# A change to a kernel

A Trainium2 kernel in raw Bass. Each change is traced through the code before it is run; then its result is given, and at the end why.

## The inputs

From the reference program:

~~~python
D_MODEL = 1024
BATCH = 1
SEQ = 256
DEPTH = 4
N_MIXERS = 3
EPS = 1e-6
SB_HEAD_DIM = 64
SB_HEADS = D_MODEL // SB_HEAD_DIM
Q_BLOCK = 128
CHUNK = 128
SG_WIDTH = D_MODEL
SG_GROUPS = 8
SG_HEAD_DIM = SG_WIDTH // SG_GROUPS
SSM_GROUP = 16
SSM_GROUPS = D_MODEL // SSM_GROUP
SSM_STATE = 64
DT_MIN = 1e-3
DT_MAX = 1e-1
D_FF = 2816
CONV_K = 3
N_A = (DEPTH + 2) // 3
N_B = (DEPTH + 1) // 3
N_C = DEPTH // 3
DEPTH_2 = 1
HEAD_DIM = 64
ROPE_DIM = HEAD_DIM // 4
ROPE_THETA = 500000.0
NORM_EPS = 1e-6
ATTN_SCALE = HEAD_DIM ** -0.5
NSA_HEADS = 8
NSA_GROUPS = 2
NSA_REP = NSA_HEADS // NSA_GROUPS
CMP_LEN = 32
CMP_STRIDE = 16
CMP_HIDDEN = 256
SEL_BLOCK = 64
SEL_TOPN = 8
WINDOW = 512
WIN_QBLOCK = 128
NSA_QCHUNK = 64
MOBA_HEADS = 8
MOBA_BLOCK = 256
MOBA_TOPK = 3
MOBA_QCHUNK = 16
PAD_MULT = 256
D_FF_2 = ((-(-8 * D_MODEL // 3)) + 255) // 256 * 256
PLE_DIM = 256
IN_COLS = sum(IN_SPLITS)
IN_CUTS = tuple(int(c) for c in np.cumsum(IN_SPLITS)[:-1])
def setup_inputs(seed=0):
    out = dict(first_inputs(seed))
    for name, value in second_inputs(seed + 1).items():
        if name != "x":
            out[name + "_2"] = value
    return out
def setup_inputs(seed=0):
    import zlib
    import numpy as np
    out = dict(_drawn_inputs(seed))
    spreads = {}
    factors = {'sg_norm_g': 2.926,
     'ssm_lam_re': 8.0,
     'ssm_log_dt': 2.749,
     'ssm_b_re': 3.601,
     'ssm_b_im': 3.583,
     'ssm_c_re': 3.63,
     'ssm_c_im': 3.501,
     'ffn_conv_b': 4.392,
     'nsa_q_gain_2': 6.33,
     'nsa_kc_gain_2': 8.0,
     'nsa_ks_gain_2': 8.0,
     'nsa_kw_gain_2': 8.0,
     'nsa_pe_k_2': 8.0,
     'nsa_pe_v_2': 3.957,
     'moba_q_gain_2': 6.347,
     'moba_k_gain_2': 7.138,
     'g_ple_2': 3.645}
    for name, (base, spread) in spreads.items():
        noise = np.random.default_rng([zlib.crc32(name.encode()), seed]).standard_normal(out[name].shape)
        drawn = base * np.exp(spread * noise) if base else spread * noise
        out[name] = __import__('jax').numpy.asarray(drawn.astype(out[name].dtype))
    for name, factor in factors.items():
        out[name] = (out[name] * factor).astype(out[name].dtype)
    return out
~~~

## The kernel

This version passes the check below. Parts that the changes do not touch are left out, as marked.

~~~python
from contextlib import ExitStack
import numpy as np
import concourse.bass as bass
from concourse import mybir
ALU = mybir.AluOpType
ACT_F = mybir.ActivationFunctionType
AX = mybir.AxisListType
F32 = mybir.dt.float32
F32R = mybir.dt.float32r
I32 = mybir.dt.int32
P = 128
T = 256
# ... lines 13 to 22 left out
SEMAPHORE = {name: of for of, names in {
# ... lines 24 to 31 left out
    "norm_dve": ("part", "scaled", "x_norm", "fn", "fn_sum"),
    "rstd_pool": ("rstd", "fn_rstd", "vg_rstd", "turn_rstd", "kc_rstd", "heads_scaled", "rope_pool", "rope_pool2", "rope_pool3", "rope_moba", "rope_nsa"),
# ... lines 34 to 45 left out
    "resid_dve": ("x_half", "x_new"),
    "ple_dve": ("pg_prod", "x_out"),
    "ple_act": ("pj", "pg_sig"),
# ... lines 49 to 56 left out
class Signals:
    def __init__(self):
        self.handle, self.count, self.value, self.final = {}, {}, {}, False
    def up(self, name, *key, by=1):
        of = SEMAPHORE.get(name, name)
        n = self.count.get(of, 0) + by
        self.count[of] = n
        assert self.value.get((name, key), n if self.final else None) == (n if self.final else None), (name, key)
        self.value[name, key] = n
        return self.handle.get(of), by
    def on(self, name, *key):
        return SEMAPHORE.get(name, name), self.value[name, key] if self.final else 0
# ... lines 69 to 71 left out
    def then_inc(self, sem, by):
        return self
NOP = Nop()
class Eng:
    def __init__(self, e, sig):
        self.e, self.sig, self.seen = e, sig, {}
    def wait_ge(self, name, value):
        if self.e is not None and self.seen.get(name, 0) < value:
            self.seen[name] = value
            self.e.wait_ge(self.sig.handle[name], value)
# ... lines 82 to 85 left out
    def activation(self, *a, **k):
        return NOP if self.e is None else self.e.activation(*a, **k)
# ... lines 88 to 91 left out
    def tensor_scalar(self, *a, **k):
        return NOP if self.e is None else self.e.tensor_scalar(*a, **k)
# ... lines 94 to 125 left out
def weight_plan(A):
# ... lines 127 to 141 left out
        up, dn = (A["ffn_w_up"][l], A["ffn_w_down"][l]) if l < 4 else (A["w_ffn_in_2"][0], A["w_ffn_out_2"][0])
# ... lines 143 to 145 left out
                    tile(("up", l, s, blk), rows(up, 0, 8, s * DFF + blk * 256, s * DFF + (blk + 1) * 256), 8, 256)
# ... lines 147 to 162 left out
    def second():
# ... lines 164 to 176 left out
        for i in range(4):
            tile(("proj", "second", i), rows(A["w_out_2"][0], i * 256, 2, 0, D), 2, D)
    def ple():
        tile(("pp",), rows(A["w_ple_proj_2"][0], 0, 2, 0, D), 2, D)
        for c in range(4):
            tile(("pg", c), rows(A["w_ple_gate_2"][0], 0, 8, c * 256, (c + 1) * 256), 8, 256)
    stick("stick0", 0), ffn(0), gating(), ffn(1), s5(), ffn(2), stick("stick1", 1), ffn(3), second(), ffn(4), ple()
# ... lines 184 to 186 left out
class Net:
    def __init__(self, nc, A, out, stack):
        self.nc, self.A, self.out = nc, A, out
        self.sig = Signals()
        self.up, self.on = self.sig.up, self.sig.on
# ... lines 192 to 197 left out
        self.xh = sb("xh", [P, KT, T], F32R)
        self.xl = sb("xl", [P, KT, T], F32R)
        self.oh = sb("oh", [P, KT, T], F32R)
        self.ol = sb("ol", [P, KT, T], F32R)
# ... lines 202 to 213 left out
        self.B = [stack.enter_context(nc.psum_tensor(f"ps{i}", [P, 512], F32)) for i in range(8)]
# ... lines 215 to 222 left out
    def small(self, name, n):
        if name not in self.smalls:
            self.smalls[name] = self.sm[:, self.sm_used:self.sm_used + n]
            self.sm_used += n
            assert self.sm_used <= 640
        return self.smalls[name]
# ... lines 229 to 242 left out
    def cut_hi(self, ac, key, ahead=NHL - 1):
# ... lines 244 to 259 left out
    def cut_lo(self, dv, key, ahead=NHL - 1):
        last = min(self.index[key] + ahead, len(self.plan) - 1)
        while self.lo_done <= last:
            i = self.lo_done
            _, _, k, n = self.plan[i]
            s = slice(0, k * n)
            if i == 0:
                dv.wait_ge(*self.on("hi_first"))
                dv.tensor_tensor(self.wlo[0][:, 0:1024], self.raw[0][:, 0:1024], self.whi[0][:, 0:1024].bitcast(F32),
                                 ALU.subtract).then_inc(*self.up("lo_first"))
                s = slice(1024, 2048)
            dv.wait_ge(*self.on("hi", i))
            dv.tensor_tensor(self.wlo[i % NHL][:, s], self.raw[i % NRAW][:, s], self.whi[i % NHL][:, s].bitcast(F32),
                             ALU.subtract).then_inc(*self.up("lo", i))
            self.lo_done += 1
# ... lines 275 to 282 left out
    def mm3(self, pe, o, ah, al, bh, bl, first, last):
        pe.matmul(o, ah, bh, start=first, stop=False)
        pe.matmul(o, ah, bl, start=False, stop=False)
        return pe.matmul(o, al, bh, start=False, stop=last)
    def feat_major(self, pe, w, m, nk, o, ah, al, k0=0, ol_of=None):
        for k in range(nk):
            if ol_of is not None:
                pe.wait_ge(*self.on("ol", ol_of, k0 + k))
            ins = self.mm3(pe, o, w[0][:, k, m * P:(m + 1) * P], w[1][:, k, m * P:(m + 1) * P], ah[:, k0 + k, :], al[:, k0 + k, :],
                           k == 0, k == nk - 1)
        return ins
    def feat_major_pair(self, pe, w, bank, st):
        for k in range(KT):
            if st in self.RAW and k == 2:
                self.raw_turn_pe(pe, st, 1, 1)
            pe.wait_ge(*self.on("xl", st, k))
            if st == "stick0" and k == 4:
                pe.wait_ge(*self.on("lo", 0))
            for m in range(2):
                o, c = bank[:, m * 256:(m + 1) * 256], slice(m * P, (m + 1) * P)
                pe.matmul(o, w[0][:, k, c], self.xh[:, k, :], start=k == m == 0, stop=False, skip_group_check=True)
                pe.matmul(o, w[0][:, k, c], self.xl[:, k, :], start=False, stop=False, skip_group_check=True)
                ins = pe.matmul(o, w[1][:, k, c], self.xh[:, k, :], start=False, stop=k == KT - 1, skip_group_check=True)
        return ins
    def tok_major(self, pe, w, nk, k0, nK, ah, al, outs, n, xl_of=None):
        for k in range(nk):
            if xl_of is not None:
                pe.wait_ge(*self.on("xl", xl_of, max(k0 + k, 1)))
            for t in range(2):
                for j in range(len(outs[t])):
                    ts = slice(t * P, (t + 1) * P)
                    ins = self.mm3(pe, outs[t][j], ah[:, k0 + k, ts], al[:, k0 + k, ts], w[0][:, k, j * n:(j + 1) * n],
                                   w[1][:, k, j * n:(j + 1) * n], k0 + k == 0, k0 + k == nK - 1)
        return ins
    def into_residual(self, pe, w, k0, key, st, first, final):
        outs = [[self.B[4 + 2 * t + j][:, :] for j in range(2)] for t in range(2)]
        hi, lo = (self.xh, self.xl) if st == "second" else (self.oh, self.ol)
        def part(k, t, j):
            return self.mm3(pe, outs[t][j], hi[:, k0 + k, t * P:(t + 1) * P], lo[:, k0 + k, t * P:(t + 1) * P],
                            w[0][:, k, j * 512:(j + 1) * 512], w[1][:, k, j * 512:(j + 1) * 512], first and k == 0, final and k == 1)
        if final and st in self.RAW_AFTER:
            nxt = self.RAW_AFTER[st]
            for t, j in ((0, 0), (1, 0), (0, 1), (1, 1)):
                if t == j == 1:
                    pe.wait_ge(*self.on("x_new", nxt, 1, 0))
                    for tt in range(2):
                        self.raw_turn_pe(pe, nxt, tt, 0)
# ... lines 330 to 337 left out
                for j in range(2):
                    part(0, t, j)
                    ins = part(1, t, j)
                    if (t, j) != (1, 1):
                        ins.then_inc(*self.up("sum", st, t, j))
            ins.then_inc(*self.up("tile", *key))
            return
        for k in range(2):
            for t in range(2):
                for j in range(2):
                    ins = part(k, t, j)
        ins.then_inc(*self.up("tile", *key))
    def add_residual(self, dv, st, nxt, key):
        if nxt in self.RAW:
            for t, j in ((0, 0), (1, 0), (0, 1), (1, 1)):
                xs, b = self.x[:, t, j * 512:(j + 1) * 512], self.B[4 + 2 * t + j]
                if t == j == 1:
# ... lines 355 to 360 stand in the diff
            for j in range(2):
                xs, b = self.x[:, t, j * 512:(j + 1) * 512], self.B[4 + 2 * t + j]
                if (t, j) == (1, 1):
                    if nxt != "second":
                        self.sums_dve(dv, nxt, 0)
                    self.diag_dve(dv, nxt, 0)
                    dv.wait_ge(*self.on("tile", *key))
                    dv.tensor_tensor(xs[:, 0:256], b[:, 0:256], xs[:, 0:256], ALU.add).then_inc(*self.up("x_half", nxt))
                    dv.tensor_tensor(xs[:, 256:512], b[:, 256:512], xs[:, 256:512], ALU.add).then_inc(*self.up("x_new", nxt, 1, 1))
                else:
                    dv.wait_ge(*self.on("sum", st, t, j))
                    dv.tensor_tensor(xs, b[:, :], xs, ALU.add).then_inc(*self.up("x_new", nxt, t, j))
                    if nxt == "second" and (t, j) == (0, 1):
                        self.final_sums_dve(dv, 0)
        self.rstd(dv, nxt, 1)
    def rstd(self, dv, st, t):
        if st == "second":
# ... lines 378 to 381 left out
    def out_proj_pe(self, pe, st, i, more=()):
# ... lines 383 to 386 left out
        for k in (i,) if st == "second" else (2 * i, 2 * i + 1):
            pe.wait_ge(*self.on("ol", st, k))
# ... lines 389 to 395 left out
        po.wait_ge(*self.on("const", "nones"))
        po.affine_select(out=self.ntri[:, :], in_=self.nones[:, :], compare_op=ALU.is_ge, fill=0.0, base=0,
                         pattern=[[-1, P]], channel_multiplier=1).then_inc(*self.up("const", "ntri"))
        po.memset(self.hpi[:, :], float(np.pi / 2)).then_inc(*self.up("const", "hpi"))
        po.memset(self.mhalf[:, :], -0.5).then_inc(*self.up("const", "mhalf"))
    def setup_sp(self, sp):
        xin = self.A["x"].rearrange("b (t p) d -> p (b t) d", p=P)
        for j in range(2):
            for t in range(2):
                c = slice(j * 512, (j + 1) * 512)
                sp.dma_start(self.x[:, t, c], xin[:, t, c]).then_inc(*self.up(f"x_in{t}{j}", by=16))
        pst = self.ar[:, 0:P]
        sp.dma_start(pst[0:64, :], self.A["norm_g"].rearrange("a b (k p) -> (a b k) p", p=P)).then_inc(*self.up("gains_in", by=16))
    def gains_pe(self, pe):
        pe.wait_ge(*self.on("gains_in"))
        pe.wait_ge(*self.on("const", "ident"))
        pe.transpose(self.B[0][:, 0:64], self.ar[0:64, 0:P], self.ident[0:64, 0:64]).then_inc(*self.up("gains_turned"))
# ... lines 413 to 422 stand in the diff
            b, c = self.raw_at(st, kt)
            ins = pe.transpose(b[:, c + t * P:c + (t + 1) * P], self.x[:, t, kt * P:(kt + 1) * P], self.ident[:, :])
            if t:
                ins.then_inc(*self.up("x_turned", st, kt))
    def raw_high_act(self, ac, st, j):
        for kt in range(4 * j, 4 * j + 4):
            b, c = self.raw_at(st, kt)
            ac.wait_ge(*self.on("x_turned", st, kt | 1))
            ac.activation(self.xh[:, kt, :], b[:, c:c + 256], ACT_F.Copy, scale=self.gcol(self.RAW[st] + kt)).then_inc(*self.up("xh", st, kt))
    def raw_low_dve(self, dv, st, j):
        for kt in range(4 * j, 4 * j + 4):
            b, c = self.raw_at(st, kt)
            dv.wait_ge(*self.on("xh", st, kt | 1))
            dv.scalar_tensor_tensor(self.xl[:, kt, :], b[:, c:c + 256], self.gcol(self.RAW[st] + kt), self.xh[:, kt, :].bitcast(F32),
                                    ALU.mult, ALU.subtract).then_inc(*self.up("xl", st, kt))
    def raw_act(self, ac, st):
        ss = self.small("ss" + st, 5)
        ac.wait_ge(*self.on("gains2" if self.RAW[st] >= 64 else "gains"))
        def squares(t, j):
            c = slice(j * 512, (j + 1) * 512)
            ac.wait_ge(*self.on("x_new", st, t, j))
            ac.activation(self.jk[:, t, c], self.x[:, t, c], ACT_F.Square, accum_out=ss[:, 2 * t + j:2 * t + j + 1]).then_inc(*self.up("squared", st, t, j))
        self.raw_high_act(ac, st, 0)
        squares(0, 0)
        squares(1, 0)
        squares(0, 1)
        self.raw_high_act(ac, st, 1)
        squares(1, 1)
    def raw_sums_dve(self, dv, st):
        ss, rs = self.small("ss" + st, 5), self.small("rs" + st, 6)
        dv.wait_ge(*self.on("squared", st, 1, 1))
        for t in range(2):
            dv.tensor_scalar(rs[:, 2 + t:3 + t], ss[:, 2 * t:2 * t + 1], ss[:, 2 * t + 1:2 * t + 2], D * EPS, ALU.add, ALU.add).then_inc(*self.up("part", st, t))
    def raw_diag_dve(self, dv, st):
        rs, dg = self.small("rs" + st, 6), self.diag(st)
        for t in range(2):
            dv.wait_ge(*self.on("rstd", st, t))
            dv.tensor_scalar(dg[:, t, :], self.ident[:, :], rs[:, t:t + 1], -32.0, ALU.mult, ALU.mult).then_inc(*self.up("scaled", st, t))
    def raw_scale_pe(self, pe, st):
        for t in range(2):
            pe.wait_ge(*self.on("scaled", st, t))
            ins = pe.matmul(self.B[3][:, t * P:(t + 1) * P], self.nones[:, :], self.diag(st)[:, t, :], start=True, stop=True)
        ins.then_inc(*self.up("r_turned", st))
# ... lines 466 to 472 stand in the diff
        banks = self.norm_banks(st)
        n = KT // len(banks)
        return self.B[banks[kt // n]], (kt % n) * 256
    def bank_read(self, st, b):
        if st == "ffn2":
            return (b % 4) // 2, 1 - b // 4
        return ((b - 4) // 2, b % 2) if b >= 4 else None
    def diag(self, st):
        return carve(self.ar, 2048, 2, P) if st == "second" else carve(self.ar, 8192, 2, P)
    def wait_x(self, e, st, t, j, half=False):
        if st == "stick0":
            e.wait_ge(*self.on(f"x_in{t}{j}"))
        elif half:
            e.wait_ge(*self.on("x_half", st))
        else:
            e.wait_ge(*self.on("x_new", st, t, j))
    def norm_act(self, ac, st, gcol, more=None):
        ss = self.small("ss" + st, 5)
        if st == "s5":
            ac.wait_ge(*self.on("s5_e", 3, 1))
        for t in range(2):
            for j in range(2):
                last = t == j == 1
                c = slice(j * 512, 768 if last else (j + 1) * 512)
                self.wait_x(ac, st, t, j, last)
                ac.activation(self.jk[:, t, c], self.x[:, t, c], ACT_F.Square,
                              accum_out=ss[:, 2 * t + j:2 * t + j + 1]).then_inc(*self.up("squared", st, t, j))
        if st == "second":
            self.wait_x(ac, st, 1, 1)
            ac.activation(self.jk[:, 1, 768:1024], self.x[:, 1, 768:1024], ACT_F.Square, accum_out=ss[:, 4:5]).then_inc(*self.up("squared", st, 1, 2))
        if more:
            more()
        self.turned_act(ac, st, gcol)
    def turned_act(self, ac, st, gcol):
# ... lines 507 to 510 left out
        for kt in range(KT):
            b, c = self.turned_at(st, kt)
            ac.wait_ge(*self.on("x_turned", st, kt // n))
            ac.activation(self.xh[:, kt, :], b[:, c:c + 256], ACT_F.Copy, scale=self.gcol(gcol + kt)).then_inc(*self.up("xh", st, kt))
    def sums_dve(self, dv, st, t):
        ss, rs = self.small("ss" + st, 5), self.small("rs" + st, 6)
        if t == 0:
            dv.wait_ge(*self.on("squared", st, 0, 1))
            dv.tensor_scalar(rs[:, 2:3], ss[:, 0:1], ss[:, 1:2], D * EPS, ALU.add, ALU.add).then_inc(*self.up("part", st, 0))
        else:
            xb = self.x[:, 1, 768:1024]
            dv.wait_ge(*self.on("squared", st, 1, 0))
            dv.tensor_scalar(rs[:, 4:5], ss[:, 2:3], D * EPS, None, ALU.add)
# ... lines 524 to 527 left out
            dv.tensor_scalar(rs[:, 3:4], ss[:, 4:5], ss[:, 3:4], rs[:, 4:5], ALU.add, ALU.add).then_inc(*self.up("part", st, 1))
    def diag_dve(self, dv, st, t):
        rs, dg = self.small("rs" + st, 6), self.diag(st)
        dv.wait_ge(*self.on("rstd", st, t))
        if st == "stick0":
            dv.wait_ge(*self.on("const", "ident"))
        dv.tensor_scalar(dg[:, t, :], self.ident[:, :], rs[:, t:t + 1], 32.0, ALU.mult, ALU.mult).then_inc(*self.up("scaled", st, t))
    def rstd_pool(self, po, st):
        rs = self.small("rs" + st, 6)
        for t in range(2):
# ... lines 538 to 540 left out
            po.tensor_tensor(rs[:, t:t + 1], rs[:, 2 + t:3 + t], self.mhalf[:, 0:1], ALU.pow).then_inc(*self.up("rstd", st, t))
    def turned_dve(self, dv, st, gcol):
        n = KT // len(self.norm_banks(st))
        for kt in range(KT):
            b, c = self.turned_at(st, kt)
            dv.wait_ge(*self.on("xh", st, n * (kt // n) + n - 1))
            dv.scalar_tensor_tensor(self.xl[:, kt, :], b[:, c:c + 256], self.gcol(gcol + kt), self.xh[:, kt, :].bitcast(F32),
                                    ALU.mult, ALU.subtract).then_inc(*self.up("xl", st, kt))
    def norm_pe(self, pe, st):
        banks, dg = self.norm_banks(st), self.diag(st)
        n = KT // len(banks)
        if st == "stick0":
            self.gains_pe(pe)
            pe.wait_ge(*self.on("gains"))
        for t in range(2):
            pe.wait_ge(*self.on("scaled", st, t))
            for kt in range(KT):
                b, c = self.turned_at(st, kt)
                read = self.bank_read(st, banks[kt // n]) if st != "stick0" and t == 0 else None
                if read:
                    pe.wait_ge(*self.on("x_new", st, *read))
                ins = pe.matmul(b[:, c + t * P:c + (t + 1) * P], self.x[:, t, kt * P:(kt + 1) * P], dg[:, t, :], start=True, stop=True)
                if t and kt % n == n - 1:
                    ins.then_inc(*self.up("x_turned", st, kt // n))
# ... lines 565 to 577 left out
    def ffn_pe(self, pe, l, hook=None):
        st = f"ffn{l}"
        raw = st in self.RAW
        for blk in range(NB + 2):
            if blk < NB:
                for s in range(2):
                    w = self.tile(pe, "up", l, s, blk)
# ... lines 585 to 594 left out
                    if raw and blk == s == 0:
                        self.raw_turn_pe(pe, st, 0, 1)
                    if blk == s == 0:
                        ins = self.feat_major_pair(pe, w, self.B[0], st)
                    else:
                        for m in range(2):
                            ins = self.feat_major(pe, w, m, 8, self.up_bank(blk, s)[:, m, :], self.xh, self.xl)
# ... lines 602 to 613 left out
    def ffn_act(self, ac, l, hook=None):
        raw = f"ffn{l}" in self.RAW
        for blk in range(NB + 2):
            if blk < NB:
                self.cut_hi(ac, ("up", l, 0, blk))
            if 1 <= blk <= NB:
# ... lines 620 to 632 left out
                ac.activation(self.oh[:, 2 * i:2 * i + 2, :], self.prod_buf(b), ACT_F.Copy).then_inc(*self.up("oh_ffn", l, b))
# ... lines 634 to 640 left out
            if blk < NB and l < 4:
# ... lines 642 to 645 left out
                for s in range(2):
                    ac.wait_ge(*(self.on("up_scaled", l, blk, s) if raw else self.on("tile", "up", l, s, blk)))
                    up = self.up_scaled()[:, 2 * s:2 * s + 2, :] if raw else self.up_bank(blk, s)
                    for m in range(2):
                        ins = ac.activation(c[:, 2 * s + m, :], up[:, m, :], ACT_F.Identity,
                                            scale=self.conv_col(l, blk, 2, s, m), bias=self.conv_col(l, blk, 3, s, m))
# ... lines 652 to 654 left out
    def ffn_dve(self, dv, l, nxt, hook=None):
        st = f"ffn{l}"
        raw = st in self.RAW
        for blk in range(NB + 2):
            if raw and blk == 0:
                self.cut_lo(dv, ("up", l, 1, 0), 0)
                self.raw_sums_dve(dv, st)
# ... lines 662 to 665 left out
            if 1 <= blk <= NB:
# ... lines 667 to 676 left out
                dv.tensor_tensor(self.ol[:, 2 * i:2 * i + 2, :], p, self.oh[:, 2 * i:2 * i + 2, :].bitcast(F32),
# ... lines 678 to 703 left out
        self.add_residual(dv, st, nxt, ("dn", l, NB - 1))
# ... lines 705 to 711 left out
    def stick_out(self, p):
        return self.B[{5: 4, 6: 0, 7: 2}.get(p, 5)]
# ... lines 714 to 717 left out
    def stick_pe(self, pe, st, early=None):
        qT, kT, v, (m_, _, w_) = self.stick_bufs()
        B = self.B
        def qk(s, c):
# ... lines 722 to 727 left out
            else:
                for m in range(2):
                    ins = self.feat_major(pe, w, m, 8, self.qk_bank(s, c)[:, m * 256:(m + 1) * 256], self.xh, self.xl)
            ins.then_inc(*self.up("tile", "qk", st, s, c))
        def vals(blk, s):
# ... lines 733 to 738 left out
            ins = self.tok_major(pe, w, 4, 4 * s, 8, self.xh, self.xl, [[B[6][:, :]], [B[7][:, :]]], 512)
# ... lines 740 to 760 left out
        def values(p):
# ... lines 762 to 768 left out
            elif 1 <= p < 5:
                pe.wait_ge(*self.on("ol", st, p - 1))
# ... lines 771 to 775 left out
        def fill(what, *key):
            if what == "proj":
                more = [("qk_out", st, 3, 1), ("v_act", st, 1), ("v_dve", st, 1), ("ol", st, 5)]
# ... lines 779 to 784 left out
        for n in range(10):
# ... lines 786 to 792 left out
            for f in self.BEFORE.get(n, ()):
# ... lines 794 to 802 left out
    def stick_act(self, ac, st, early=None):
        qT, kT, v, (_, ln_, w_) = self.stick_bufs()
        B = self.B
        def qk(s, c):
# ... lines 807 to 809 left out
            if c == 0:
                ac.activation(qT[:, 2 * s:2 * s + 2, :], bv, ACT_F.Copy, scale=0.125).then_inc(*self.up("qk_out", st, s, c))
# ... lines 812 to 824 left out
        def high(p):
            ac.wait_ge(*self.on("values", st, p))
            ac.activation(self.oh[:, p, :], self.stick_out(p)[:, 0:256], ACT_F.Copy).then_inc(*self.up("oh", st, p))
        qk(0, 0)
        qk(0, 1)
        for n in range(10):
# ... lines 831 to 840 left out
            for f in self.BEFORE.get(n, ()):
# ... lines 842 to 853 left out
    def stick_dve(self, dv, st, nxt, early=None):
        qT, kT, v, (m_, ln_, _) = self.stick_bufs()
        B = self.B
        def low(p):
            dv.wait_ge(*self.on("oh", st, p))
            dv.tensor_tensor(self.ol[:, p, :], self.stick_out(p)[:, 0:256], self.oh[:, p, :].bitcast(F32), ALU.subtract).then_inc(*self.up("ol", st, p))
# ... lines 860 to 872 left out
        for n in range(10):
            if 2 <= n and n != 6:
                low(n - 2)
            for f in self.BEFORE.get(n, ()):
# ... lines 877 to 896 left out
        self.add_residual(dv, st, nxt, ("proj", st, 3))
    def stick_pool(self, po, st, early=None):
# ... lines 899 to 935 left out
        B, cst = self.B, self.cst
# ... lines 937 to 958 left out
        B = self.B
# ... lines 960 to 982 left out
    def gating_pe(self, pe):
        _, vg, _, _, _ = self.gating_bufs()
        B = self.B
        for blk in range(2):
            for s in range(2):
                w = self.tile(pe, "gv", blk, s)
                ins = self.tok_major(pe, w, 4, 4 * s, 8, self.xh, self.xl, [[B[2 * blk][:, :]], [B[2 * blk + 1][:, :]]], 512,
# ... lines 990 to 999 left out
        for s in range(4):
# ... lines 1001 to 1003 left out
            for m in range(2):
                ins = self.feat_major(pe, w, m, 8, B[4 + s % 3][:, m * 256:(m + 1) * 256], self.xh, self.xl)
# ... lines 1006 to 1013 left out
    def gating_act(self, ac):
        uT, vg, _, jk, gb = self.gating_bufs()
        B, ss = self.B, self.small("ssg", 2)
# ... lines 1017 to 1025 left out
        def high(g):
            ac.wait_ge(*self.on("sg_prod", g))
            ac.activation(self.oh[:, g, :], gb[g % 3], ACT_F.Copy).then_inc(*self.up("oh", "gate", g))
# ... lines 1029 to 1042 left out
    def gating_pool(self, po):
        ss, rs = self.small("ssg", 2), self.small("rsg", 2)
        po.wait_ge(*self.on("vg_mean"))
        po.tensor_tensor(rs, ss, self.mhalf[:, 0:2], ALU.pow).then_inc(*self.up("vg_rstd"))
    def gating_dve(self, dv, nxt):
        uT, vg, bB, jk, gb = self.gating_bufs()
        ss, rs = self.small("ssg", 2), self.small("rsg", 2)
# ... lines 1050 to 1058 left out
        def product(g):
# ... lines 1060 to 1062 left out
            if g >= 3:
                dv.wait_ge(*self.on("ol", "gate", g - 3))
# ... lines 1065 to 1070 left out
            dv.wait_ge(*self.on("oh", "gate", g))
            dv.tensor_tensor(self.ol[:, g, :], gbuf, self.oh[:, g, :].bitcast(F32), ALU.subtract).then_inc(*self.up("ol", "gate", g))
        for s in range(4):
            self.cut_lo(dv, ("gu", s))
            if s == 0:
                dv.wait_ge(*self.on("vg_rstd"))
                dv.tensor_scalar(vg[:, 0, :], vg[:, 0, :], rs[:, 0:1], None, ALU.mult)
                dv.tensor_scalar(vg[:, 1, :], vg[:, 1, :], rs[:, 1:2], None, ALU.mult).then_inc(*self.up("vg_scaled"))
# ... lines 1079 to 1084 left out
        self.add_residual(dv, "gate", nxt, ("proj", "gate", 3))
    def s5_views(self):
# ... lines 1087 to 1090 left out
        pr = self.small("s5p", 192)
# ... lines 1092 to 1112 left out
    def s5_masks(self):
        m = self.small("s5m", 8)
        return m[:, 0:2], m[:, 2:4], m[:, 4:6]
    def s5_params_pool(self, po):
# ... lines 1117 to 1124 left out
        po.iota(self.small("s5i", 4).bitcast(I32)[:, 0:1], [[0, 1]], base=0, channel_multiplier=1).then_inc(*self.up("s5_iota"))
# ... lines 1126 to 1217 left out
    def s5_powers_pool(self, po):
# ... lines 1219 to 1226 left out
        po.tensor_tensor(b["DE"], self.small("s5eye", 32).unsqueeze(1).to_broadcast([P, 8, 32]),
# ... lines 1228 to 1245 left out
    def s5_prep_pe(self, pe, l):
# ... lines 1247 to 1254 left out
        def at1(blk):
# ... lines 1256 to 1258 left out
            for j in self.S5_B.get(blk, ()):
# ... lines 1260 to 1293 left out
    def s5_prep_act(self, ac, l):
        k, b = self.s5_views(), self.s5_prep_bufs()
        def at0(blk):
            if blk == 4:
# ... lines 1298 to 1302 left out
                ac.activation(k["cs"], k["t3"], ACT_F.Sin, scale=-1.0, bias=self.hpi[:, 0:1]).then_inc(*self.up("s5_cos"))
        def at1(blk):
            for j in self.S5_B.get(blk + 1, ()):
# ... lines 1306 to 1425 left out
    def s5_pe(self, pe):
        U4, _, R = self.s5_bufs()
        B = self.B
# ... lines 1429 to 1470 left out
        def glu(hf, c, s):
# ... lines 1472 to 1478 left out
            pe.wait_ge(*self.on("ol", "s5", 2 * s + 1))
# ... lines 1480 to 1503 left out
        for hf in range(2):
            glu(hf, 1, 1)
            if hf:
                pe.wait_ge(*self.on("x_new", "ffn2", 1, 0))
# ... lines 1508 to 1535 left out
    def s5_magnitudes(self, ac, j):
# ... lines 1537 to 1541 left out
        ac.activation(mg[:, :, :, 0], par6[:, 0:1].unsqueeze(2).to_broadcast([P, 4, 2]), ACT_F.Copy, scale=0.0).then_inc(*self.up("s5_mag", j))
# ... lines 1543 to 1560 left out
    def s5_act(self, ac):
        _, yT, R = self.s5_bufs()
        B = self.B
        def gelu(n):
            ac.wait_ge(*self.on("y", 2 * n + 1))
            if n:
                ac.wait_ge(*self.on("ol", "s5", n - 1))
            ac.activation(yT, B[2 + n % 2][:, :].rearrange("p (a b) -> p a b", b=256), ACT_F.Gelu_apprx_tanh).then_inc(*self.up("y_gelu", n))
            ac.wait_ge(*self.on("y_gelu", n))
            ac.activation(self.oh[:, 2 * n:2 * n + 2, :], yT, ACT_F.Copy).then_inc(*self.up("oh", "s5", n))
# ... lines 1571 to 1616 left out
        for hf in range(2):
            self.cut_hi(ac, ("glu", hf, 1, 1))
            self.cut_hi(ac, ("glu", hf, 0, 1))
            for t in range(2):
                g = self.ar[:, 4096 + 512 * (2 * hf + t):4608 + 512 * (2 * hf + t)]
                ac.wait_ge(*(self.on("tile", "glu", hf, 1, 1) if t else self.on("glu_first", hf, 1, 1)))
                ac.activation(g, self.glu_bank(hf, 1, t)[:, :], ACT_F.Sigmoid).then_inc(*self.up("glu_gate", hf, t))
# ... lines 1624 to 1634 left out
    def s5_dve(self, dv, nxt):
        U4, yT, R = self.s5_bufs()
        mag4, B = self.s5_views()["mag4"], self.B
# ... lines 1638 to 1668 left out
        def low(n):
            dv.wait_ge(*self.on("oh", "s5", n))
            dv.tensor_tensor(self.ol[:, 2 * n:2 * n + 2, :], yT, self.oh[:, 2 * n:2 * n + 2, :].bitcast(F32),
                             ALU.subtract).then_inc(*self.up("ol", "s5", n))
# ... lines 1673 to 1705 left out
        for hf in range(2):
            self.cut_lo(dv, ("glu", hf, 1, 1))
            self.cut_lo(dv, ("glu", hf, 0, 1), 2 - hf)
            if hf:
                self.raw_low_dve(dv, nxt, 0)
            for t in range(2):
# ... lines 1712 to 1717 left out
                dv.tensor_tensor(xs, xs, g, ALU.add).then_inc(*self.up("x_new", nxt, t, hf))
        self.raw_low_dve(dv, nxt, 1)
    def nsa_views(self):
# ... lines 1721 to 1726 left out
        for name, n in (("iv", 8), ("an", 24), ("sn", 24), ("cs", 24), ("rt", 24), ("pf", 3)):
            v[name] = self.small(name, n)
        v["pi"] = self.small("pi", 3).bitcast(I32)
        return v
    def nsa_prep_pool(self, po):
# ... lines 1732 to 1734 left out
        po.wait_ge(*self.on("x_new", "ffn3", 1, 1))
# ... lines 1736 to 1785 left out
    def nsa_prep_act(self, ac):
        v = self.nsa_views()
        def at(blk):
            if blk == 8:
# ... lines 1790 to 1793 left out
                ac.activation(v["cs"], v["rt"], ACT_F.Sin, scale=-1.0, bias=self.hpi[:, 0:1]).then_inc(*self.up("nsa_cos"))
# ... lines 1795 to 1829 left out
    def final_rstd_pool(self, po):
        rs = self.small("rsf", 4)
        po.wait_ge(*self.on("fn", 1))
        po.tensor_tensor(rs[:, 2:4], rs[:, 0:2], self.mhalf[:, 0:2], ALU.pow).then_inc(*self.up("fn_rstd"))
    def final_sums_dve(self, dv, t):
        st, v = "second", self.nsa_views()
        s2, rs = self.small("sf2", 5), self.small("rs" + st, 6)
# ... lines 1837 to 1839 left out
        for o, lo, hi, j in parts:
# ... lines 1841 to 1843 left out
            if o == 2:
                dv.wait_ge(*self.on("fn_sum", 2))
                dv.tensor_scalar(rs[:, 4:5], s2[:, 2:3], D * EPS * EPS, None, ALU.add).then_inc(*self.up("part", st, 1, 0))
        if t == 0:
            dv.wait_ge(*self.on("fn_sum", 1))
            dv.tensor_scalar(rs[:, 2:3], s2[:, 0:1], s2[:, 1:2], D * EPS * EPS, ALU.add, ALU.add).then_inc(*self.up("part", st, 0))
        else:
            dv.wait_ge(*self.on("fn_sum", 4))
            dv.wait_ge(*self.on("part", st, 1, 0))
            dv.tensor_scalar(rs[:, 3:4], s2[:, 4:5], s2[:, 3:4], rs[:, 4:5], ALU.add, ALU.add).then_inc(*self.up("part", st, 1))
# ... lines 1854 to 1856 left out
    def final_norm_dve(self, dv):
        v, s1, rs = self.nsa_views(), self.small("sssecond", 5), self.small("rsf", 4)
        dv.tensor_scalar(rs[:, 0:1], s1[:, 0:1], s1[:, 1:2], D * EPS, ALU.add, ALU.add)
        dv.tensor_scalar(rs[:, 1:2], s1[:, 2:3], s1[:, 3:4], D * EPS, ALU.add, ALU.add).then_inc(*self.up("fn", 0))
        dv.wait_ge(*self.on("fn", 0))
        dv.tensor_tensor(rs[:, 1:2], rs[:, 1:2], s1[:, 4:5], ALU.add).then_inc(*self.up("fn", 1))
        self.turned_dve(dv, "second", 104)
        dv.wait_ge(*self.on("fn_rstd"))
        dv.tensor_scalar(rs[:, 2:4], rs[:, 2:4], 32.0, None, ALU.mult).then_inc(*self.up("fn", 2))
    def x_norm_dve(self, dv):
        v, rs = self.nsa_views(), self.small("rsf", 4)
        dv.wait_ge(*self.on("fn", 2))
        dv.wait_ge(*self.on("x_turned", "second", 7))
        for t in range(2):
            for c in (0, 512):
                xs = self.x[:, t, c:c + 512]
                ins = dv.scalar_tensor_tensor(xs, xs, rs[:, 2 + t:3 + t], v["FG"][:, c:c + 512], ALU.mult, ALU.mult)
# ... lines 1874 to 1882 left out
    def mix_views(self):
        a, a2 = self.ar, self.ar2
        v = {"QK": carve(a, 0, 2, 28, 64), "VV": carve(a, 3584, 2, 12, 64), "GT": carve(a, 5120, 2, 24),
             "SQ": [carve(a, 5184 + 512 * i, 8, 64) for i in range(3)], "RSQ": carve(a, 6720, 2, 28), "RSC": carve(a, 6784, 4, 256), "RSN": carve(a2, 4608, 4, 192),
             "QT": carve(a2, 0, 14, 256), "KT2": carve(a2, 3584, 2, 2, 256), "kcv": carve(a, 9216, 2, 256),
             "fh": self.oh[:, :, :].rearrange("p a b -> p (a b)"), "fl": self.ol[:, :, :].rearrange("p a b -> p (a b)"),
# ... lines 1889 to 1894 left out
        st = self.small("cmp_st", 48)
        v["mx"], v["sums"], v["rcp"] = st[:, 0:16], st[:, 16:32], st[:, 32:48]
        v["sv"] = [self.small(f"sv{i}", 6) for i in range(6)]
        return v
    def second_pe(self, pe):
        N, V, B = self.nsa_views(), self.mix_views(), self.B
        QK, QT, VV = V["QK"], V["QT"], V["VV"]
        def block(name):
            bk = self.BLOCK_BANKS[name]
            for s in range(2):
# ... lines 1905 to 1910 left out
                self.tok_major(pe, w, 4, 4 * s, 8, self.xh, self.xl, [[B[bk[t]][:, :]] for t in range(2)], 512).then_inc(*self.up("tile", name, s))
        w = self.tile(pe, "kc")
        self.feat_major_pair(pe, w, B[0], "second").then_inc(*self.up("tile", "kc"))
# ... lines 1914 to 1931 left out
        for k in range(KT):
            ins = self.mm3(pe, B[2][0:24, 0:256], w[0][:, k, :], w[1][:, k, :], self.xh[:, k, :], self.xl[:, k, :], k == 0, k == KT - 1)
# ... lines 1934 to 1939 left out
        for i in range(4):
            self.out_proj_pe(pe, "second", i, [("gate_mul", 1, 1)])
# ... lines 1942 to 1954 left out
    def merge_pe(self, pe, w, i, s):
        b = self.B[self.MERGE_BANK[i, s]]
        for n, k in enumerate((0, 1, 2, 3) if i % 2 == 0 else (0, 2, 1, 3)):
            pe.wait_ge(*self.on("ol", "y", 2 + k // 2 if i % 2 == 0 else k % 2))
            kk = 4 + k if i % 2 == 0 else k
            for m in range(2):
                o, c = b[:, m * 256:(m + 1) * 256], slice((2 * s + m) * P, (2 * s + m + 1) * P)
                pe.matmul(o, w[0][:, k, c], self.oh[:, kk, :], start=n == m == 0, stop=False, skip_group_check=True)
                pe.matmul(o, w[0][:, k, c], self.ol[:, kk, :], start=False, stop=False, skip_group_check=True)
                ins = pe.matmul(o, w[1][:, k, c], self.oh[:, kk, :], start=False, stop=n == 3, skip_group_check=True)
        ins.then_inc(*(self.up("tile", "mup", i) if s else self.up("mup_half", i)))
    def y_turn_pe(self, pe, V, p):
        src, bank = V["OA"].rearrange("p t h d -> p t (h d)"), self.B[self.Y_TURN[p][1]]
        for k, kt in enumerate(range(KT)[self.y_tiles(p)]):
            for t in range(2):
                ins = pe.transpose(bank[:, k * 256 + t * P:k * 256 + (t + 1) * P], src[:, t, kt * P:(kt + 1) * P], self.ident[:, :])
        ins.then_inc(*self.up("y_turned", p))
    def y_turn_act(self, ac, p):
        ac.wait_ge(*self.on("y_turned", p))
        ac.activation(self.oh[:, self.y_tiles(p), :], self.B[self.Y_TURN[p][1]][:, :].rearrange("p (a b) -> p a b", b=256),
                      ACT_F.Copy).then_inc(*self.up("oh", "y", p))
    def y_turn_dve(self, dv, p):
        dv.wait_ge(*self.on("oh", "y", p))
        dv.tensor_tensor(self.ol[:, self.y_tiles(p), :], self.B[self.Y_TURN[p][1]][:, :].rearrange("p (a b) -> p a b", b=256),
                         self.oh[:, self.y_tiles(p), :].bitcast(F32), ALU.subtract).then_inc(*self.up("ol", "y", p))
# ... lines 1980 to 1982 left out
    def attend_pe(self, pe, N, V):
        B, QT, VV, side = self.B, V["QT"], V["VV"], self.B[7]
# ... lines 1985 to 2053 left out
        def c_values(t):
            pe.wait_ge(*(self.on("cmp_out", 0) if t else self.on("ol", "y", 3)))
            pe.matmul(side[:, :], V["PC"][:, t, :], N["BD"].rearrange("p a b -> p (a b)"), start=True,
                      stop=True).then_inc(*self.up("c_out", t))
        def compress(c, i):
            w = self.tile(pe, "cmp", c, i)
            pe.wait_ge(*self.on("qt_act", 6))
            for l in range(8):
                o = (c * 16 + 8 * i + l) * 30
                ins = self.mm3(pe, side[0:30, 256 * c:256 * c + 256], V["fh"][:, o:o + 30], V["fl"][:, o:o + 30], w[0][:, l, :], w[1][:, l, :],
                               i == 0 and l == 0, i == 1 and l == 7)
            ins.then_inc(*self.up("tile", "cmp", c, i))
        def gate(i, m):
# ... lines 2067 to 2069 left out
            ins = self.feat_major(pe, self.w_gate, m, 8, B[6][:, m * 256:(m + 1) * 256], self.xh, self.xl)
# ... lines 2071 to 2078 left out
        for n in range(28):
# ... lines 2080 to 2118 left out
            if n in self.Y_SIDE:
                p = self.Y_SIDE[n]
                pe.wait_ge(*self.on("a_norm", {2: 3, 3: 7, 0: 19}[p]))
                pe.wait_ge(*{2: self.on("c_pc"), 3: self.on("ol", "y", 2), 0: self.on("cmp_out", 1)}[p])
# ... lines 2123 to 2125 left out
        pe.wait_ge(*self.on("ol", "y", 0))
# ... lines 2127 to 2129 left out
    def second_act(self, ac):
        N, V, B = self.nsa_views(), self.mix_views(), self.B
# ... lines 2132 to 2177 left out
        ac.activation(V["GTF"], B[2][0:24, 0:256], ACT_F.Sigmoid).then_inc(*self.up("mix_sig"))
        self.attend_act(ac, N, V)
        for i in (1, 3):
            self.cut_hi(ac, ("mup", 3) if i == 1 else ("proj", "second", 0))
            for s2 in (i - 1, i):
                ac.wait_ge(*self.on("gate_sum", s2))
                ac.activation(self.xh[:, 2 * s2:2 * s2 + 2, :], V["GZ"][0][s2], ACT_F.Copy).then_inc(*self.up("oh", "second", s2))
        for i in range(1, 4):
            self.cut_hi(ac, ("proj", "second", i))
# ... lines 2187 to 2190 left out
    def attend_act(self, ac, N, V):
        side = self.B[7]
        def gate_sig(br, s):
            gz = V["GZ"][br][s]
            ac.wait_ge(*self.on("gz_out", 4 * br + s))
            ac.activation(gz, gz, ACT_F.Sigmoid).then_inc(*self.up("gz_sig", br, s))
        for n in range(28):
# ... lines 2198 to 2210 left out
            if n < 24:
                p_, sv = V["PB"][n % 3], V["sv"][n % 6]
                ac.wait_ge(*self.on("a_nmax", n))
                for i, (lo, hi) in enumerate(((0, P), (P, 384))):
                    ins = ac.activation(p_[:, lo:hi], p_[:, lo:hi], ACT_F.Exp, scale=SCALE, bias=sv[:, i:i + 1], accum_out=sv[:, 2 + i:3 + i])
# ... lines 2216 to 2223 left out
            if n == self.C_SCORES + 1:
                ac.wait_ge(*self.on("sc_top"))
                ac.activation(V["sc16"], V["sc16"], ACT_F.Exp, scale=SCALE).then_inc(*self.up("sc_exp"))
# ... lines 2227 to 2285 left out
    def second_dve(self, dv, nxt):
        N, V, B = self.nsa_views(), self.mix_views(), self.B
# ... lines 2288 to 2355 left out
        for i in (1, 3):
# ... lines 2357 to 2362 left out
            if i == 3:
                self.cut_lo(dv, ("proj", "second", 0))
            for s2 in (i - 1, i):
                dv.wait_ge(*self.on("oh", "second", s2))
                dv.tensor_tensor(self.xl[:, 2 * s2:2 * s2 + 2, :], V["GZ"][0][s2], self.xh[:, 2 * s2:2 * s2 + 2, :].bitcast(F32),
                                 ALU.subtract).then_inc(*self.up("ol", "second", s2))
        for i in range(1, 4):
            self.cut_lo(dv, ("proj", "second", i), 2 if i < 3 else 1)
        self.add_residual(dv, "second", nxt, ("proj", "second", 3))
# ... lines 2372 to 2382 left out
    def attend_dve(self, dv, N, V):
        B, side, OA = self.B, self.B[7], V["OA"]
# ... lines 2385 to 2392 left out
        for n in range(29):
# ... lines 2394 to 2407 left out
            if self.TURN.get(n - 1) in (0, 2):
# ... lines 2409 to 2516 left out
                        ins = pe.transpose(b[:, kk * 256 + t * P:kk * 256 + (t + 1) * P], ps[:, t, kk * P:(kk + 1) * P], self.ident[:, :])
                ins.then_inc(*self.up("p_turned"))
        return at
    def p_turn_act(self, ac):
        def at(blk):
            if blk == 2:
                ac.wait_ge(*self.on("p_turned"))
                ac.activation(self.oh[:, 6:8, :], self.B[2][:, :].rearrange("p (a b) -> p a b", b=256), ACT_F.Copy).then_inc(*self.up("oh", "p"))
        return at
    def p_turn_dve(self, dv):
        def at(blk):
            if blk == 2:
                dv.wait_ge(*self.on("oh", "p"))
                dv.tensor_tensor(self.ol[:, 6:8, :], self.B[2][:, :].rearrange("p (a b) -> p a b", b=256), self.oh[:, 6:8, :].bitcast(F32),
                                 ALU.subtract).then_inc(*self.up("prep_out", 4, 2))
        return at
    def ple_pe(self, pe):
# ... lines 2534 to 2541 stand in the diff
                for k in range(8):
# ... lines 2543 to 2568 stand in the diff
            cc = slice(c * 256, (c + 1) * 256)
            for t in range(2):
                dv.wait_ge(*self.on("pg_sig", c, t))
                dv.tensor_tensor(sg[:, t, cc], sg[:, t, cc], pj[:, t, cc], ALU.mult).then_inc(*self.up("pg_prod", c, t))
                dv.wait_ge(*self.on("pg_prod", c, t))
                dv.tensor_tensor(self.x[:, t, cc], self.x[:, t, cc], sg[:, t, cc], ALU.add).then_inc(*self.up("x_out", c, t))
    def stores(self, sp):
        dst = self.out.rearrange("b (t p) d -> p (b t) d", p=P)
        for c in range(4):
            cc = slice(c * 256, (c + 1) * 256)
            for t in range(2):
                sp.wait_ge(*self.on("x_out", c, t))
                sp.dma_start(dst[:, t, cc], self.x[:, t, cc]).then_inc(*self.up("stored", c, t, by=16))
        sp.wait_ge(*self.on("stored", 3, 1))
    def sync(self, sp):
        self.setup_sp(sp)
        self.loads(sp)
        self.stores(sp)
    def gpsimd(self, po):
# ... lines 2588 to 2598 left out
        self.rstd_pool(po, "ffn2")
        self.rstd_pool(po, "stick1")
        self.stick_pool(po, "stick1")
        self.rstd_pool(po, "ffn3")
        self.nsa_prep_pool(po)
        self.rstd_pool(po, "second")
        self.final_rstd_pool(po)
        self.second_pool(po)
        self.rstd_pool(po, "ffn4")
        self.rstd_pool(po, "ple")
    def scalar(self, ac):
        self.hi_done = 0
        ac.preload_act_table_set("natural_log_exp_and_others")
        self.norm_act(ac, "stick0", 0, more=lambda: self.cut_hi(ac, ("qk", "stick0", 0, 0), 0))
        self.stick_act(ac, "stick0")
        self.norm_act(ac, "ffn0", 8)
        self.ffn_act(ac, 0, self.s5_prep_act(ac, 0))
        self.norm_act(ac, "gate", 16)
        self.gating_act(ac)
        self.norm_act(ac, "ffn1", 24)
        self.ffn_act(ac, 1, self.s5_prep_act(ac, 1))
        self.norm_act(ac, "s5", 32)
        self.s5_act(ac)
        self.raw_act(ac, "ffn2")
        self.ffn_act(ac, 2)
        ac.preload_act_table_set("natural_log_exp_and_others")
        self.norm_act(ac, "stick1", 48)
        self.stick_act(ac, "stick1")
        self.raw_act(ac, "ffn3")
        self.ffn_act(ac, 3, self.nsa_prep_act(ac))
        self.norm_act(ac, "second", 104, more=lambda: ac.wait_ge(*self.on("nsa_rot")))
        self.second_act(ac)
        self.raw_act(ac, "ffn4")
        self.ffn_act(ac, 4, self.p_turn_act(ac))
        self.ple_act(ac)
    def vector(self, dv):
        self.lo_done = 0
        self.rstd(dv, "stick0", 0)
        self.gains_dve(dv)
        self.rstd(dv, "stick0", 1)
        self.cut_lo(dv, ("qk", "stick0", 0, 0), 0)
        self.turned_dve(dv, "stick0", 0)
        self.stick_dve(dv, "stick0", "ffn0", self.early_dve(dv))
        self.turned_dve(dv, "ffn0", 8)
        self.ffn_dve(dv, 0, "gate", self.s5_prep_dve(dv, 0))
        self.turned_dve(dv, "gate", 16)
        self.gating_dve(dv, "ffn1")
        self.turned_dve(dv, "ffn1", 24)
        self.ffn_dve(dv, 1, "s5", self.s5_prep_dve(dv, 1))
        self.turned_dve(dv, "s5", 32)
        self.s5_dve(dv, "ffn2")
        self.ffn_dve(dv, 2, "stick1")
        self.turned_dve(dv, "stick1", 48)
        self.stick_dve(dv, "stick1", "ffn3")
        self.ffn_dve(dv, 3, "second", self.nsa_prep_dve(dv))
        self.final_norm_dve(dv)
        self.second_dve(dv, "ffn4")
        self.ffn_dve(dv, 4, "ple", self.p_turn_dve(dv))
        self.ple_dve(dv)
    def tensor(self, pe):
        self.tiles_used = 0
        self.norm_pe(pe, "stick0")
        self.stick_pe(pe, "stick0", self.early_pe(pe))
        self.norm_pe(pe, "ffn0")
        self.ffn_pe(pe, 0, self.s5_prep_pe(pe, 0))
        self.norm_pe(pe, "gate")
        self.gating_pe(pe)
        self.norm_pe(pe, "ffn1")
        self.ffn_pe(pe, 1, self.s5_prep_pe(pe, 1))
        self.norm_pe(pe, "s5")
        self.s5_pe(pe)
        self.ffn_pe(pe, 2)
        self.norm_pe(pe, "stick1")
        self.stick_pe(pe, "stick1")
        self.ffn_pe(pe, 3, self.nsa_prep_pe(pe))
        self.norm_pe(pe, "second")
# ... lines 2675 to 2713 left out
~~~

## The check

Each version is built for the chip and then run in the instruction-level simulator with its race detector on. The run must end, and the outputs must be finite and agree with the reference within bounds. A version can fail by a data race, a semaphore race, a deadlock, NaN or inf, wrong values, a read of memory that it has not written, or a refusal by the build. The simulator fills memory that was never written with NaN and refuses most reads of bytes that still belong to an earlier tile. The race detector takes semaphore waits and drains, with what follows from them, as order. Queue order serves between TensorE's matmuls and transposes, except in the row-tile case below; on another engine it does not order a compute instruction's write after an earlier compute instruction's read, whatever the distance. It also counts as data races, when nothing orders them, two engines on one PSUM bank and 32-partition quadrant, reads included; two matmuls from different row tiles of one tiling mode into one bank and quadrant; and two Pool instructions in which different Q7 cores both read or both write the same 16 partitions, the cores being counted from each operand's start partition. A wait on an engine's compute instruction covers its earlier compute instructions. Most reads of SBUF or PSUM bytes last written under another tensor's name are refused, padding included.

## Change 1, to the kernel above

~~~diff
--- before.py
+++ after.py
@@ -355,6 +355,8 @@
                     self.raw_low_dve(dv, nxt, 0)
                 dv.wait_ge(*(self.on("tile", *key) if t == j == 1 else self.on("sum", st, t, j)))
                 dv.tensor_tensor(xs, b[:, :], xs, ALU.add).then_inc(*self.up("x_new", nxt, t, j))
+            if nxt == "ple":
+                self.cut_lo(dv, ("pp",), 1)
             self.raw_low_dve(dv, nxt, 1)
             return
         for t in range(2):
@@ -413,10 +415,11 @@
     def gains_dve(self, dv):
         dv.wait_ge(*self.on("gains_turned"))
         dv.tensor_copy(self.gt[:, 0:64], self.B[0][:, 0:64]).then_inc(*self.up("gains"))
-    RAW = {"ffn2": 40, "ffn3": 56, "ffn4": 72}
-    RAW_AFTER = {"stick1": "ffn3", "second": "ffn4"}
+    RAW = {"ffn2": 40, "ffn3": 56, "ffn4": 72, "ple": 80}
+    RAW_AFTER = {"stick1": "ffn3", "second": "ffn4", "ffn4": "ple"}
+    RAW_BANKS = {"ffn2": (4, 5, 6, 7), "ple": (4, 6, 5, 7)}
     def raw_at(self, st, kt):
-        return self.B[((4, 5, 6, 7) if st == "ffn2" else (4, 6, 5, 3))[kt // 2]], kt % 2 * 256
+        return self.B[self.RAW_BANKS.get(st, (4, 6, 5, 3))[kt // 2]], kt % 2 * 256
     def raw_turn_pe(self, pe, st, t, j):
         pe.wait_ge(*self.on("x_new", st, t, j))
         for kt in range(4 * j, 4 * j + 4):
@@ -466,7 +469,7 @@
     def raw_scale(self):
         return self.ar[:, 5120:5376]
     NORM_BANKS = {"stick0": (4, 5, 0, 1, 2, 3, 6, 7), "stick1": (4, 5, 0, 1, 2, 3, 6, 7), "s5": (4, 5, 0, 1, 2, 3, 6, 7),
-                  "ffn2": (0, 1, 4, 5, 6, 7, 2, 3), "ple": (4, 5, 6, 7)}
+                  "ffn2": (0, 1, 4, 5, 6, 7, 2, 3), }
     def norm_banks(self, st):
         return self.NORM_BANKS.get(st, (0, 1, 2, 3, 4, 5, 6, 7))
     def turned_at(self, st, kt):
@@ -2534,8 +2537,12 @@
         B = self.B
         w = self.tile(pe, "pp")
         outs = [[B[2 * t + j][:, :] for j in range(2)] for t in range(2)]
-        self.tok_major(pe, w, 2, 0, 2, self.oh[:, 6:8, :], self.ol[:, 6:8, :], outs, 512).then_inc(*self.up("tile", "pp"))
-        self.norm_pe(pe, "ple")
+        for k in range(2):
+            if k:
+                self.raw_turn_pe(pe, "ple", 0, 1)
+                self.raw_turn_pe(pe, "ple", 1, 1)
+            ins = self.tok_major(pe, [h[:, k:k + 1, :] for h in w], 1, k, 2, self.oh[:, 6:8, :], self.ol[:, 6:8, :], outs, 512)
+        ins.then_inc(*self.up("tile", "pp"))
         for c in range(4):
             w = self.tile(pe, "pg", c)
             for t in range(2):
@@ -2543,26 +2550,33 @@
                     pe.wait_ge(*self.on("xl", "ple", max(k, 1)))
                     ins = self.mm3(pe, B[4 + c][:, t * 256:(t + 1) * 256], self.xh[:, k, t * P:(t + 1) * P], self.xl[:, k, t * P:(t + 1) * P],
                                    w[0][:, k, :], w[1][:, k, :], k == 0, k == 7)
+                if t == 0:
+                    ins.then_inc(*self.up("pg_half", c))
             ins.then_inc(*self.up("tile", "pg", c))
     def ple_act(self, ac):
         pj, sg = self.ple_bufs()
         B = self.B
+        self.raw_act(ac, "ple")
         self.cut_hi(ac, ("pp",))
-        self.norm_act(ac, "ple", 80)
         ac.wait_ge(*self.on("tile", "pp"))
         for t in range(2):
             for j in range(2):
                 ac.activation(pj[:, t, j * 512:(j + 1) * 512], B[2 * t + j][:, :], ACT_F.Copy).then_inc(*self.up("pj", t, j))
         for c in range(4):
             self.cut_hi(ac, ("pg", c))
-            ac.wait_ge(*self.on("tile", "pg", c))
             for t in range(2):
-                ac.activation(sg[:, t, c * 256:(c + 1) * 256], B[4 + c][:, t * 256:(t + 1) * 256], ACT_F.Sigmoid).then_inc(*self.up("pg_sig", c, t))
+                ac.wait_ge(*self.on("pg_half", c) if t == 0 else self.on("tile", "pg", c))
+                ac.wait_ge(*self.on("scaled", "ple", t))
+                ac.activation(sg[:, t, c * 256:(c + 1) * 256], B[4 + c][:, t * 256:(t + 1) * 256], ACT_F.Sigmoid,
+                              scale=self.small("rsple", 6)[:, 4 + t:5 + t]).then_inc(*self.up("pg_sig", c, t))
     def ple_dve(self, dv):
         pj, sg = self.ple_bufs()
-        self.cut_lo(dv, ("pp",), 1)
-        self.turned_dve(dv, "ple", 80)
+        rs = self.small("rsple", 6)
+        self.raw_sums_dve(dv, "ple")
         self.cut_lo(dv, ("pp",))
+        for t in range(2):
+            dv.wait_ge(*self.on("rstd", "ple", t))
+            dv.tensor_scalar(rs[:, 4 + t:5 + t], rs[:, t:t + 1], 32.0, None, ALU.mult).then_inc(*self.up("scaled", "ple", t))
         dv.wait_ge(*self.on("pj", 1, 1))
         for c in range(4):
             self.cut_lo(dv, ("pg", c))
~~~

### Trace

1. Hunks in order.
- add_residual, RAW path: for nxt "ple" adds `self.cut_lo(dv, ("pp",), 1)` between the four adds and `raw_low_dve(nxt, 1)`.
- RAW tables: "ple" gets gain column 80, `RAW_AFTER["ffn4"] = "ple"`, banks (4, 6, 5, 7).
- NORM_BANKS loses "ple".
- ple_pe: pp is split by k, with the two j=1 turns between the trips; `norm_pe` goes; new signal `pg_half` after t=0.
- ple_act: `raw_act` comes before `cut_hi(pp)`; the sigmoid waits on `pg_half` for t=0 and `scaled`, and takes a [P, 1] scale.
- ple_dve: `raw_sums_dve`, then `rs[:, 4:6]` = 32 * rstd; `turned_dve` goes.

2. Turn banks. With (4, 6, 5, 7), kt 0,1 go to B4, 2,3 to B6, 4,5 to B5, 6,7 to B7. The residual sums sit in B[4+2t+j]: (0,0) B4, (1,0) B6, (0,1) B5, (1,1) B7. The j=0 turns are issued in into_residual after `x_new(ple,1,0)`, which follows `x_new(ple,0,0)` on the Vector queue, so B4 and B6 have been read. That is closed by that wait.

3. The j=1 turns. `raw_turn_pe("ple", 0, 1)` waits only for `x_new(ple,0,1)` but writes kt 6,7 into B7, from which DVE still reads sum (1,1). Is B7 free? Before these turns PE takes `self.tile(pe, "pp")`, which needs pp's low half. In the printed code that half is cut by the new `cut_lo(dv, ("pp",), 1)`, after the (1,1) add, and a wait on a Vector instruction covers its earlier ones. So B7 is ordered if no unseen call in ffn_dve cut pp sooner; lines 678 to 703 and the body of `tile` are left out. It stays a possible weakness, not a finding.

4. Deadlock around pp. ACT in `raw_act` reaches `raw_high_act(ple, 1)` and waits for `x_turned` of kt 5 and 7, which PE issues after pp's k=0 trip. That trip needs hi(pp), while `cut_hi(ac, ("pp",))` now stands after `raw_act`. Is hi(pp) cut before? `cut_hi` looks ahead NHL-1 tiles, and pp comes right after the ffn4 tiles in the plan. The calls for the last down tiles are in left-out lines 652 to 654, so the printed lines do not settle it, though a call on the last down tile with any lookahead covers pp. On DVE, `cut_lo(pp, 1)` also waits for hi(pg0). If that is still uncut, DVE has already signalled lo(pp), PE can turn, ACT finishes `raw_act` and then cuts pg0 under `cut_hi(pp)`. ACT's `raw_act` needs no later DVE work. No cycle is visible there.

5. The split of pp. Trip k=0 passes `h[:, 0:1, :]`, k0=0, nK=2: start is true, stop false. Trip k=1 passes `h[:, 1:2, :]` with k0=1: start false, stop true, and `ah[:, 1, ts]`. Each output is a whole bank of B0 to B3. The transposes between the trips go to B5 and B7, so they clear no bits of the open groups. The sums are the same as before.

6. Statistics. `raw_act` squares four 512-wide pieces into ss[:, 0:4], each after its `x_new`. `raw_sums_dve` waits for the last and writes rs[:, 2:4], signalling `part` once per t; the RAW path returns before `self.rstd`, so there is no second signal. Pool writes rs[:, 0:2]. DVE waits for `rstd` and writes rs[:, 4+t], within six columns, with scale +32. The diagonal of the other RAW stages (`raw_diag_dve`) uses -32 against `nones`; here no `nones` takes part, so the sign is right. Out partitions of pg are tokens of half t, so a per-partition scale is the right axis, and a [P, 1] SBUF pointer scale is legal for ACTIVATE. ACT waits for `scaled(ple, t)`, so the bytes are written first.

7. pg's first writes. For c=0 PE waits for `xl(ple, 1)` before touching B4. That signal follows DVE's reads of kt 0,1, and ACT's reads precede it through `xh`. For c=1 to 3, all xl of kt 0 to 7 have been waited for. B5, B6 and B7 are closed by those waits.

8. `pg_half`. PE's loop at c=0: for t=0, 24 matmuls go into `B[4][:, 0:256]`, the last carrying `up("pg_half", 0)`. With no wait other than those on xl, already met, t=1 begins 24 matmuls into `B[4][:, 256:512]`, and the last of those carries `up("tile", "pg", 0)`. ACT at t=0 waits for `pg_half(0)` and `scaled(ple, 0)`, then reads `B[4 + c][:, 0:256]`. Both sides use bank 4, all 128 partitions, thus all four quadrants. Columns 0:256 and 256:512 of fp32 share the 2 KiB bank. The Trainium skill's PSUM page says that a TensorE write and a ScalarE read in one bank and quadrant collide even at disjoint columns.

9. Could another wait hold the read until t=1 ends? The old `ac.wait_ge(*self.on("tile", "pg", c))` did, and it now comes only on the t=1 pass, after the t=0 read. `cut_hi(pg c)` reaches at most NHL-1 tiles ahead, and its slot reuse can need only the tile NHL before the one it cuts, which is at the latest pg c-1, never pg c. `scaled` comes from DVE after `raw_sums_dve`, the cut of pp and Pool's rstd; none of these wait for pg matmuls. The pj copies need only tile pp. For c=3, the last trip, `cut_hi` has nothing further to cut, and ACT again has only `pg_half(3)`. So in all four trips the read and the t=1 writes are unordered, in both directions: PE does not wait for `pg_sig` either.

10. Remaining places. DVE's product waits for `pg_sig(c, t)`, unchanged. `pg_half` is a new name with one incrementing engine and rising counts; its semaphore comes from left-out code keyed by name. The stores still follow `x_out`.

11. Weighing. The lasting fault is step 8: the ACT read of half a bank while TensorE fills its other half, present in every c and closed by no printed wait. The B7 question of step 3 would be the same kind if it came earlier. A hang over hi(pp) is the main alternative, and rests on unseen lines. The forecast is a data race, reported as a PSUM bank conflict between the sigmoid's t=0 read and the t=1 pg matmuls.

Verdict before the run: it fails with a data race (chance of passing: 4 in 100).

### Result

The version failed with a data race.

~~~text
PsumBankConflict: PSUM bank conflict (core 0): DVE READ(ps7) and the earlier PE WRITE(ps7) both use PSUM bank 7, partitions 0-31, and nothing orders them: the earlier instruction is PE instruction #11243 and engine DVE is only synchronized with PE instructions through #11227.
Prior Instruction I-18525 :  PE Matmult out=[dt.float32@ps7_set+256:[[512, 128], [1, 128]]] in=[dt.float32@ident_set:[[128, 128], [1, 128]], dt.float32@xres_set+896:[[2048, 128], [1, 128]]] start_tensor_calc=True stop_tensor_calc=True is_transpose=True tile_size=(128, 128) tile_position=(0, 0) 
Current Instruction I-6330 : DVE TensorTensor wait:S[tile]>=253 out=[dt.float32@xres_set+1536:[[2048, 128], [1, 512]]] in=[dt.float32@ps7_set:[[512, 128], [1, 512]], dt.float32@xres_set+1536:[[2048, 128], [1, 512]]] op=AluOpType.add  update:S[resid_dve]++1
~~~

## Trying a fix

The conflict is on ps7. The prior PE instruction #11243 transposes from xres+896, so t = 0, kt = 7, into columns 256 up: this is `raw_turn_pe("ple", 0, 1)`. The current DVE instruction adds xres+1536, so (t, j) = (1, 1), and is synchronized with PE only through #11227. That turn waits for `x_new(ple, 0, 1)` alone. Step 3 let pp's low half order it; likely an unseen earlier cut already covers pp. The change set this off by placing kt 6, 7 in B7. PE must wait for `x_new(ple, 1, 1)` before the first j = 1 turn; swapping the turns would signal `x_turned` too early. Step 8 names the same slip at pg: t = 1 fills the bank the sigmoid reads. Free bank `B[c]` for t = 1, after `pj`, keeps `pg_half`.

~~~diff
--- before.py
+++ after.py
@@ -2540,4 +2540,5 @@
         for k in range(2):
             if k:
+                pe.wait_ge(*self.on("x_new", "ple", 1, 1))
                 self.raw_turn_pe(pe, "ple", 0, 1)
                 self.raw_turn_pe(pe, "ple", 1, 1)
@@ -2547,7 +2548,9 @@
             w = self.tile(pe, "pg", c)
             for t in range(2):
+                if t:
+                    pe.wait_ge(*self.on("pj", 1, 1))
                 for k in range(8):
                     pe.wait_ge(*self.on("xl", "ple", max(k, 1)))
-                    ins = self.mm3(pe, B[4 + c][:, t * 256:(t + 1) * 256], self.xh[:, k, t * P:(t + 1) * P], self.xl[:, k, t * P:(t + 1) * P],
+                    ins = self.mm3(pe, B[4 + c - 4 * t][:, 0:256], self.xh[:, k, t * P:(t + 1) * P], self.xl[:, k, t * P:(t + 1) * P],
                                    w[0][:, k, :], w[1][:, k, :], k == 0, k == 7)
                 if t == 0:
@@ -2568,5 +2571,5 @@
                 ac.wait_ge(*self.on("pg_half", c) if t == 0 else self.on("tile", "pg", c))
                 ac.wait_ge(*self.on("scaled", "ple", t))
-                ac.activation(sg[:, t, c * 256:(c + 1) * 256], B[4 + c][:, t * 256:(t + 1) * 256], ACT_F.Sigmoid,
+                ac.activation(sg[:, t, c * 256:(c + 1) * 256], B[4 + c - 4 * t][:, 0:256], ACT_F.Sigmoid,
                               scale=self.small("rsple", 6)[:, 4 + t:5 + t]).then_inc(*self.up("pg_sig", c, t))
     def ple_dve(self, dv):
~~~

The new wait puts the DVE read of B7 before both j = 1 turns. The (1, 1) add needs only PE work already issued, so no cycle arises. Each pg half now has its own bank, and `pj(1, 1)` closes the reads of B0 to B3; those copies need tile pp but no pg result. The remaining risk is a hidden fault in left-out lines, such as buffer overlap or the slot waits around pp. A pass is more likely than not. Chance of passing: 80 in 100.

The patched version passed the check.

The run confirms that the wait on `x_new` (1,1) orders the kt 7 turn, a cure; not run on a chip. The bank split was not tested alone. The t=0 turns of kt 4 and 5 into B5 now wait for it too and need not; waiting before kt 6 would do. For c = 0, `pj(1, 1)` is later than B0 needs. "Set this off by placing kt 6, 7 in B7" is false: the old `"ple": (4, 5, 6, 7)` did so too. That an earlier cut covers pp rests on left-out lines.

## Why change 1 failed

The rule is in the check: two engines on one PSUM bank and quadrant need an order, reads included. The Trainium skill's PSUM page makes it a hardware error too. Before the change `norm_pe` supplied the order through `bank_read`, where bank 7 gives `x_new` (1,1). The transposes can also overwrite sums not yet read, so a chip could be harmed, depending on timing (not run).

The trace in hindsight. Right outcome, but not by the reported cause: the forecast rested on step 8, while the message names the B7 pair of step 3. Step 11 is false: "reported as a PSUM bank conflict between the sigmoid's t=0 read and the t=1 pg matmuls"; the report is of DVE's residual add against a PE transpose.

Step 3 saw the missing wait, then called it "a possible weakness, not a finding" on left-out lines; the result settles that doubt as a fault. Step 4's hang also rested on left-out lines; the patched version ends, keeping that order.

Step 8's fault follows from the printed code, though no run reports it. The patched version lacks it: t=1 goes to `B[4 + c - 4 * t]`, bank c, after the wait on `pj` (1,1).

To carry over. When transposes or matmuls lose the wait that held them behind another engine's read of PSUM, match each destination bank with the last read of that bank and find a wait that puts the read first, on the read itself or on something ordered after it. A wait on the source data being ready frees the bank only if it also comes after that read: `x_new` (0,1) does so for B5, not for B7.
